# A change to a kernel

A Trainium2 kernel in raw Bass. Each change is traced through the code before it is run; then its result is given, and at the end why.

## The inputs

From the reference program:

~~~python
D_MODEL = 1024
BATCH = 1
SEQ = 512
DEPTH = 2
DEC_BATCH = 8
DEC_SEQ = 4
PAST_LEN = 512
PAGE_SIZE = 128
N_MIXERS = 2
N_ATTN_LAYERS = (DEPTH + 1) // 2
N_REC_LAYERS = DEPTH // 2
N_HEADS = 16
HEAD_DIM = D_MODEL // N_HEADS
KV_GROUPS = 2
HEADS_PER_GROUP = N_HEADS // KV_GROUPS
CMP_BLOCK = 32
CMP_STRIDE = 16
CMP_HIDDEN = 256
SEL_BLOCK = 64
SEL_TOPK = 16
WINDOW = 512
Q_BLOCK = 64
NSA_Q_COLS = N_HEADS * HEAD_DIM
NSA_KV_COLS = 6 * KV_GROUPS * HEAD_DIM
NSA_IN_COLS = NSA_Q_COLS + NSA_KV_COLS + 3 * N_HEADS
ATTN_SCALE = HEAD_DIM ** -0.5
FORCE_SCORE = 1e6
NEG_INF = -1e30
D_RNN = D_MODEL
RG_BLOCKS = 4
RG_BLOCK_DIM = D_RNN // RG_BLOCKS
RG_CONV = 4
RG_C = 8.0
D_FF = 3 * D_MODEL
FFN_CONV = 3
D_PLE = 256
ALPHA = (2 * DEPTH) ** 0.25
BETA = (8 * DEPTH) ** -0.25
LN_EPS = 1e-5
kernel_name = 'nsa_rglru_convffn_hybrid_step'
~~~

The reference program's inputs, by name, type and shape:

~~~text
x_prompt: float32 [1, 512, 1024]
x_sample: float32 [8, 4, 1024]
cache_nsa_kv: float32 [1, 40, 128, 4, 2, 64]
cache_nsa_win: float32 [1, 8, 512, 2, 2, 64]
state_rglru_h: float32 [1, 8, 1024]
state_rglru_conv: float32 [1, 8, 3, 1024]
state_ffn_conv: float32 [2, 8, 2, 6144]
page_table: int32 [8, 4]
p_prompt: float32 [2, 1, 512, 256]
p_sample: float32 [2, 8, 4, 256]
nsa_w_in: float32 [1, 1024, 1840]
nsa_w_out: float32 [1, 1024, 1024]
nsa_cmp_pe: float32 [1, 2, 32, 64]
nsa_cmp_w1: float32 [1, 2, 32, 64, 256]
nsa_cmp_b1: float32 [1, 2, 256]
nsa_cmp_w2: float32 [1, 2, 256, 64]
rg_w_in: float32 [1, 1024, 2048]
rg_conv_w: float32 [1, 4, 1024]
rg_conv_b: float32 [1, 1024]
rg_gate_a_w: float32 [1, 4, 256, 256]
rg_gate_a_b: float32 [1, 1024]
rg_gate_x_w: float32 [1, 4, 256, 256]
rg_gate_x_b: float32 [1, 1024]
rg_lambda: float32 [1, 1024]
rg_w_out: float32 [1, 1024, 1024]
ffn_w_up: float32 [2, 1024, 6144]
ffn_conv_w: float32 [2, 3, 6144]
ffn_conv_b: float32 [2, 6144]
ffn_w_down: float32 [2, 3072, 1024]
ln_mix_g: float32 [2, 1024]
ln_mix_b: float32 [2, 1024]
ln_ffn_g: float32 [2, 1024]
ln_ffn_b: float32 [2, 1024]
ple_w_proj: float32 [2, 256, 1024]
ple_w_gate: float32 [2, 1024, 1024]
~~~

## The kernel

This version passes the check below. Parts that the changes do not touch are left out, as marked.

~~~python
from contextlib import ExitStack
import numpy as np
import concourse.bass as bass
from concourse import mybir
F32 = mybir.dt.float32
F32R = mybir.dt.float32r
BF16 = mybir.dt.bfloat16
I32 = mybir.dt.int32
ALU = mybir.AluOpType
ACT = mybir.ActivationFunctionType
AX_X = mybir.AxisListType.X
P = 128
D = 1024
KT = D // P
SEQ = 512
NB, NS = 8, 4
HALF = 272
HP = 256
TOK = 2 * HALF
# ... lines 20 to 22 left out
NJ = 8
PAGES = 4
NC = 31
SCALE = HD ** -0.5
NEG = -1e30
ALPHA = 4 ** 0.25
EPS = 1e-5
FT = 24
THIRD = 8
CH = KT * P
OPW = 4624
# ... lines 34 to 42 stand in the diff
    taker, pair, bank, last_user = [], [], [], []
    piece, load_after, slot_of, turn_of, load_order = [], [], [], [], []
    turns, slot_freed = [0] * 4, [None] * 4
    where, piece_at = {}, {}
# ... lines 47 to 53 left out
    def new_piece(kind, at):
        piece.append((kind, at))
# ... lines 56 to 60 left out
    def item(who, p, its_banks, pieces):
        o = len(taker)
        taker.append(who)
        pair.append(p)
        bank.append(its_banks)
        for c in pieces:
            last_user[c] = o
        return o
    def plain(name, tiles, takers, chunks_of, pair_of=None):
# ... lines 70 to 72 left out
        for _ in range(n_chunks):
# ... lines 74 to 78 left out
        for n in range(tiles):
            p = pair_of(n) if pair_of else len(taker) % 2
            item(takers(n), p, (2 * p, 2 * p + 1), [base + c for c in chunks_of(n)])
    def crossed(name):
        first_piece[name], first_item[name] = len(piece), len(taker)
        for d in range(2):
            slots = (2, 3, next_slot(), next_slot())
            c = [chunk(slot) for slot in slots]
            if d == 0:
                load_order[-2:-2] = c[0:2]
                load_order.extend(c[2:4])
# ... lines 90 to 108 stand in the diff
    plain("w_out", 8, lambda n: "dve", one)
    for layer in (0, 1):
        if layer == 1:
# ... lines 112 to 117 left out
        for t in range(3):
            plain(f"up{layer}{t}", 16, lambda n: "act", one, lambda n: (1, 0, 2, 3)[n % 4])
            if t in CROSSED:
# ... lines 121 to 127 left out
    before = [sorted({x for b in bank[o] for x in [max((x for x in range(o) if b in bank[x]), default=None)] if x is not None})
              for o in range(len(bank))]
# ... lines 130 to 132 left out
 SLOT_OF, TURN_OF, WHERE, PIECE_AT) = plan()
N_CHUNKS, N_PIECES = len(SLOT_OF), len(PIECE)
RAWS, SLOTS, AHEAD = 2, 4, 3
def taken(o):
    return TAKER[o], sum(1 for t in TAKER[:o + 1] if t == TAKER[o])
# ... lines 138 to 150 left out
def build(nc, a, outs):
    ctx = ExitStack()
    with ctx:
        def sb(name, cols, dt=F32, parts=P):
            return ctx.enter_context(nc.sbuf_tensor(name, [parts, cols], dt))
        def sem(name):
            return ctx.enter_context(nc.semaphore(name))
# ... lines 158 to 160 left out
        HI, LO = sb("HI", SLOTS * CH, F32R), sb("LO", SLOTS * CH, F32R)
# ... lines 162 to 164 left out
        GL_AT = X_AT - 4 * OPW
        GH_AT = GL_AT - 4 * OPW
# ... lines 167 to 188 left out
        (CACHE, VM, KS, QS, KC, GT, GS, _, KT4, KR, XPR, VH_), at = carve(0, sizes)
        (_, W2, HPR, AT, _, GTC, _, HS), _ = carve(at, [128, 256, 128, 578, 30, TOK, 0, 1024])
# ... lines 191 to 199 left out
        (PB,), _ = carve(at, [2048])
# ... lines 201 to 213 left out
        LATER = [nc.alloc_sbuf_tensor_at(f"LATER{e}", [P, 96], F32, offset=GH_AT - 4 * 256 + 384 * e)[:, :] for e in range(2)]
# ... lines 215 to 219 left out
        (PP, SQ, RS, LT), at_ln = carve(0, [KT * TOK, 2 * TOK, TOK, 2 * TOK])
        at_taps = NA - (9 * U + 3 * HALF + 48 * 34)
        (EXT, CV, G1, PR_EVEN, ST, CS), _ = carve(at_taps, [4 * U, 4 * U, U, 3 * HALF, 48 * 16, 48 * 18])
        (MP, _, DELTA, PRAW), _ = carve(at_ln, [TOK, TOK, TOK, 2 * TOK])
        XS2 = over("XS2", ARENA_AT, at_ln + TOK, TOK)
        BLOCK, TRIO = 4 * P, 3 * HALF
        (TF, PR_ODD, SUMS, MORE), at_end = carve(4 * TRIO, [4 * TRIO, TOK, 2 * BLOCK, 2 * CH])
# ... lines 227 to 235 stand in the diff
        (REC, RR, VV, REXT, RCV, RTM, LAST), _ = carve(0, [KT * TOK, KT * TOK, KT * TOK, 2 * UR, UR, 2 * TOK, 8 * 36])
        GB = nc.alloc_sbuf_tensor_at("GB", [P, KT * TOK], F32, offset=GL_AT)[:, :]
        def t3(ap, n=KT):
            return ap.rearrange("p (k t) -> p k t", k=n)
        X3, PP3, REC3, RR3, VV3, GB3 = t3(X[:, :]), t3(PP), t3(REC), t3(RR), t3(VV), t3(GB)
        XH3, XL3 = t3(XH[:, 0:KT * TOK]), t3(XL[:, 0:KT * TOK])
        GH3, GL3 = t3(GH[:, 0:KT * TOK]), t3(GL[:, 0:KT * TOK])
        OPERANDS = ((XH, XL, XH3, XL3), (GH, GL, GH3, GL3))
# ... lines 244 to 254 left out
        def product_halves(p):
            if p % 2:
                return halves(PR_ODD)
            return PR_EVEN.rearrange("p (s t) -> p s t", s=3)[:, 0:3:2, :]
        def banks(o):
            b = 2 * PAIR[o]
            return PS[:, b:b + 2, 0:HALF]
# ... lines 262 to 268 stand in the diff
        act_chain, dve_chain, pool_chain = sem("act_chain"), sem("dve_chain"), sem("pool_chain")
        phase_end = sem("phase_end")
        x_back = sem("x_back")
# ... lines 272 to 296 left out
        delta_ready, x_biased = sem("delta_ready"), sem("x_biased")
# ... lines 298 to 302 left out
        prod_done = sem("prod_done")
# ... lines 304 to 313 left out
        PROD0 = (2, 2 + 24 + 8 + 2)
# ... lines 315 to 396 left out
            def did(self, ins):
                self.n += 1
                ins.then_inc(self.s, 1)
            def sync(self):
                self.eng.wait_ge(self.s, self.n)
        def wait_taken(eng, o):
            who, n = taken(o)
            eng.wait_ge(act_took if who == "act" else dve_took, n)
        def up_item(layer, m):
            return O0[f"up{layer}{m // 16}"] + m % 16
        def down_item(layer, t, n):
            return O0[f"down{layer}{t}"] + n
        def product_item(layer, t, d, step, q):
            return WHERE[f"down{layer}{t}", d, step, q]
        def product_piece(layer, t, d, step, q):
            return PIECE_AT[f"down{layer}{t}", d, step, q]
        def product_bank(o):
# ... lines 414 to 423 stand in the diff
            return FIRST_BLOCK[n]
        def at_phase(eng, n):
            eng.wait_ge(phase_end, 3 * n)
            if n == 1:
                eng.wait_ge(tr_done, 2)
            elif n == 2:
                eng.wait_ge(ot_done, 2)
            elif n == 3:
                eng.wait_ge(tile_done, O0["rec"])
        def landed(eng, c):
            eng.wait_ge(raw_landed[SLOT_OF[c]], 16 * TURN_OF[c])
        def nth(c):
            return sum(1 for kind, _ in PIECE[:c + 1] if kind == PIECE[c][0])
        def split_source(c):
            kind, at = PIECE[c]
            return SUMS if kind == "sums" else RAW_HOME[SLOT_OF[at]]
        def split_hi(act, c):
            kind, at = PIECE[c]
# ... lines 442 to 444 left out
            elif kind == "main":
                act.wait_ge(s4_summed, nth(c))
            elif kind == "sums":
                act.wait_ge(s1_summed, 2 * nth(c))
            else:
                act.wait_ge(s3_summed, nth(c))
            if c >= SLOTS:
                act.wait_ge(tile_done, LAST_USER[c - SLOTS] + 1)
            nc.scalar.activation(HI[:, s * CH:(s + 1) * CH], split_source(c), ACT.Copy).then_inc(hi_ready, 1)
        def split_lo(dve, c):
            s = c % SLOTS
            dve.wait_ge(hi_ready, c + 1)
            nc.vector.tensor_tensor(LO[:, s * CH:(s + 1) * CH], split_source(c),
                                    HI[:, s * CH:(s + 1) * CH].bitcast(F32), ALU.subtract).then_inc(lo_ready, 1)
        class Splits:
            def __init__(self, eng, fn):
                self.eng, self.fn, self.c, self.cap = eng, fn, 0, N_PIECES
            def after(self, o, more=0):
                self.upto(min((USED_UP[o] if o >= 0 else 0) + AHEAD + more, self.cap))
            def upto(self, c):
                while self.c < c:
                    if self.c < N_PIECES:
                        self.fn(self.eng, self.c)
                    self.c += 1
        block = ctx.enter_context(nc.Block())
        @block.sync
        def _(sp):
            W = a["w_stream"]
            def load(c):
                sp.dma_start(RAW_HOME[SLOT_OF[c]], W[c * P:(c + 1) * P, :]).then_inc(raw_landed[SLOT_OF[c]], 16)
# ... lines 475 to 479 left out
            for c in LOAD_ORDER[RAWS:]:
                if LOAD_AFTER[c] is not None:
                    sp.wait_ge(lo_ready, LOAD_AFTER[c] + 1)
# ... lines 483 to 506 left out
        def _(pool):
# ... lines 508 to 555 left out
            pool.wait_ge(act_took, 7)
            gsc = a["gate_scratch"]
            with nc.allow_non_contiguous_dma(reason="48 gates per sampled token, 4 bytes each"):
                for h in range(2):
                    for bs in range(4 * NS):
                        rows = gsc[h].rearrange("(b j s) r -> b s j r", b=4, j=NJ)[bs // NS, bs % NS]
                        pool.dma_start(rows, GTC[0:48, h * HALF + HP + bs:h * HALF + HP + bs + 1]).then_inc(gate_dma, 16)
# ... lines 563 to 594 left out
            def tail(layer, ph):
# ... lines 596 to 599 left out
                def first_tap(t, n):
# ... lines 601 to 610 left out
                    pool.wait_ge(prod_done, 8 * t + (PROD0[layer] + n // 2 - 1))
                    g.tensor_copy(CS[:, 144 * t + 18 * f:144 * t + 18 * f + 2], e[:, SEQ:SEQ + 2]).then_inc(pool_chain, 1)
                    g.tensor_copy(CS[:, 144 * t + 18 * f + 2:144 * t + 18 * f + 18].rearrange("p (b c) -> p b c", b=NB),
# ... lines 614 to 693 stand in the diff
                chain.n += 2 * 48
                chain.sync()
                pool.dma_start(outs["ffn_conv"][layer], CS[:, :]).then_inc(out_dma, 16)
# ... lines 697 to 708 left out
        def _(act):
# ... lines 710 to 737 left out
            for n in range(15):
                act.wait_ge(tile_done, n + 1)
# ... lines 740 to 749 left out
                elif n == 6:
                    s.activation(halves(GTC[0:48, :]), o[0:48, :, :], ACT.Sigmoid).then_inc(act_took, 1)
                else:
# ... lines 753 to 755 left out
                    chain.did(s.activation(QF[:, j, :].rearrange("p (h t) -> p h t", h=2), o[:, :, 0:HP], ACT.Copy,
                                           scale=SCALE))
# ... lines 758 to 773 left out
            def q_hi(at):
                for j in range(at, at + 4, 2):
                    for gg in range(2):
                        rows = slice(64 * gg, 64 * gg + 64)
# ... lines 778 to 888 left out
            def sample_exps(v):
                u = 64 + v
                nm, _, sm, _ = maxima(v)
# ... lines 892 to 929 left out
            def centred(idx, o0, layer=None):
                def part(k):
# ... lines 932 to 935 left out
                    if layer is not None:
                        s.activation(with_params(OPERANDS[1 - layer][0])[:, k, :, 0:HALF], halves(X3[:, k, :]), ACT.Copy,
                                     scale=par(f"ln_mg{layer}", k)).then_inc(dg_hi, 1)
                    s.activation(SQ8[k], X3[:, k, :], ACT.Square).then_inc(sq_ready, 1)
                for k in range(KT):
                    if k == 7:
                        part(7)
                    act.wait_ge(tile_done, o0 + k + 1)
                    splits.after(o0 + k)
                    if k == 2:
                        act.wait_ge(shift_done, idx + 1)
                        s.activation(halves(MP), PS[:, 4:6, 0:HALF], ACT.Copy, scale=4.0).then_inc(shift_took, 1)
# ... lines 948 to 954 left out
            def root(idx):
                act.wait_ge(v_ready, idx + 1)
                s.activation(RS, LT[:, 0:TOK], ACT.Abs_reciprocal_sqrt).then_inc(r0_ready, 1)
# ... lines 958 to 960 left out
            def tail(layer):
                if layer == 0:
                    s.activation(SMALL[:, 508:509], SMALL[:, 1:2], ACT.Copy).then_inc(mid_hi, 1)
                ah, _, ah3, _ = OPERANDS[layer]
                _, _, bh3, _ = OPERANDS[1 - layer]
                up0 = up_item(layer, 0)
                nb = 48 * layer
                def tap_source(m):
# ... lines 969 to 971 left out
                    act.wait_ge(tile_done, o + 1)
# ... lines 973 to 980 left out
                    s.activation(es[:, :, :, 2:6], src[:, :, HP:HALF].rearrange("p h (b s) -> p h b s", b=4),
                                 ACT.Identity, bias=bias).then_inc(act_took, 1)
                def gelu(p):
                    n = 2 * (p % 8)
                    act.wait_ge(ext_free, EXT0[layer] + 2 * p + 1)
                    act.wait_ge(prod_done, PROD0[layer] + p)
                    s.activation(G1[:, 0:UO], CV[:, (n % 4) * U:(n % 4) * U + UO], ACT.Gelu_apprx_tanh).then_inc(gelu_done, 1)
                def product_hi(p):
                    act.wait_ge(prod_done, PROD0[layer] + p + 1)
                    if p // 8 in CROSSED and p % 2 == 0:
                        act.wait_ge(t1_sum, 4 * crossed_before(layer, p // 8) + p % 8 // 2 + 1)
                        s.activation(bh3[:, p % 8, :], PR_EVEN[:, 0:TOK], ACT.Copy).then_inc(mid_hi, 1)
                    else:
                        s.activation(halves(bh3[:, p % 8, :]), product_halves(p), ACT.Copy).then_inc(mid_hi, 1)
                def operand_hi(t, j):
# ... lines 996 to 1006 stand in the diff
                splits.after(up0)
                tap_source(0)
# ... lines 1009 to 1020 left out
                for t in range(3):
                    for n in range(16):
# ... lines 1023 to 1025 left out
                        if t == 0 and n < 9:
                            act.wait_ge(tile_done, o + 1)
# ... lines 1028 to 1032 left out
                        if t == 0:
                            if n == 6:
                                gelu(1)
                                product_hi(1)
                            else:
                                if n in highs:
                                    product_hi(highs[n])
# ... lines 1040 to 1042 left out
                            if n >= 12:
                                for k in (2 * n - 24, 2 * n - 23):
                                    act.wait_ge(in_lo, IN_COUNT[f"ln1_{layer}"] + k + 1)
                                    s.activation(X3[:, k, :], X3[:, k, :], ACT.Identity, bias=par(f"ln_mb{layer}", k)).then_inc(x_biased, 1)
                        elif n == 15:
                            pass
                        elif n % 2:
# ... lines 1050 to 1070 stand in the diff
                idx = 2 * layer + 1
                centred(idx, down_item(layer, 2, 0))
                def proj(k):
                    o = O0[f"proj{layer}"] + k
                    act.wait_ge(tile_done, o + 1)
# ... lines 1076 to 1079 left out
                    s.activation(halves(PP3[:, k, :]), banks(o), ACT.Copy).then_inc(act_took, 1)
# ... lines 1081 to 1095 left out
                for k in range(KT):
                    o = O0[f"gate{layer}"] + k
                    if layer == 1 and k == 7:
                        act.wait_ge(y_ready, 14)
                        act.wait_ge(last_half, 1)
                        s.activation(LT[:, TOK:TOK + HALF], banks(o)[:, 0, :], ACT.Sigmoid).then_inc(last_gate, 1)
                        act.wait_ge(tile_done, o + 1)
                        s.activation(LT[:, TOK + HALF:2 * TOK], banks(o)[:, 1, :], ACT.Sigmoid).then_inc(act_took, 1)
                        continue
                    act.wait_ge(tile_done, o + 1)
                    if k >= 2:
                        act.wait_ge(y_ready, 8 * layer + k - 1)
                    s.activation(halves(LT[:, (k % 2) * TOK:(k % 2 + 1) * TOK]), banks(o), ACT.Sigmoid)\
                        .then_inc(act_took, 1)
                    splits.after(o)
                    if layer == 0:
                        act.wait_ge(y_ready, k + 1)
                        s.activation(XH3[:, k, :], X3[:, k, :], ACT.Copy).then_inc(in_hi, 1)
                        if k == 3:
                            act.wait_ge(lam_ready, 1)
                            s.activation(SMALL[:, 40:48], SMALL[:, 40:48], ACT.Exp, scale=-1.0).then_inc(sp_ready, 1)
# ... lines 1117 to 1119 left out
            for n in range(8):
                o = O0["rec"] + n
                act.wait_ge(tile_done, o + 1)
# ... lines 1123 to 1201 left out
        def _(dve):
# ... lines 1203 to 1251 left out
            def q_lo(at):
                for j in range(at, at + 4, 2):
                    for gg in range(2):
                        dve.wait_ge(q_split, j + gg + 1)
                        rows, other = slice(64 * gg, 64 * gg + 64), slice(64 - 64 * gg, 128 - 64 * gg)
# ... lines 1257 to 1279 left out
            for n in range(8):
# ... lines 1281 to 1283 left out
                if n % 2:
# ... lines 1285 to 1288 left out
                    rows = lambda ap: ap.rearrange("p (r c) -> p r c", c=32)
# ... lines 1290 to 1305 left out
                if n == 3:
                    q_lo(0)
                    dve.wait_ge(w2_took, 1)
                    for gg in range(2):
                        rows = slice(64 * gg, 64 * gg + 64)
# ... lines 1311 to 1321 left out
                if n == 5:
                    dve.wait_ge(qk_hi, 4)
                    for gg in range(2):
                        rows = slice(64 * gg, 64 * gg + 64)
# ... lines 1326 to 1430 left out
            def sample_max(x):
                u = 64 + x
                nm, nm2, _, _ = maxima(x)
# ... lines 1434 to 1458 left out
            def sample_scales(x):
                _, _, sums, sc = maxima(x)
# ... lines 1461 to 1468 left out
            def sample_sum(x):
                hb, gg = x // 2, x % 2
                _, _, _, sc = maxima(x)
# ... lines 1472 to 1518 left out
            def residual(o, k, scale):
                dve.wait_ge(tile_done, o + 1)
                dve.wait_ge(dve_took, taken(o)[1] - 1)
                v.scalar_tensor_tensor(out=halves(X3[:, k, :]), in0=halves(X3[:, k, :]), scalar=scale,
                                       in1=banks(o), op0=ALU.mult, op1=ALU.add).then_inc(dve_took, 1)
# ... lines 1524 to 1658 left out
            def tail(layer):
                _, _, ah3, al3 = OPERANDS[layer]
                ah, al = OPERANDS[layer][0:2]
                _, _, bh3, bl3 = OPERANDS[1 - layer]
# ... lines 1663 to 1720 left out
                def product(p):
# ... lines 1722 to 1727 left out
                    if p >= 2:
                        thirds = crossed_before(layer, (p - 2) // 8) + ((p - 2) // 8 in CROSSED)
                        pairs = 4 * thirds - (3 - (p - 2) % 8 // 2 if (p - 2) // 8 in CROSSED else 0)
                        dve.wait_ge(t_sum, 3 * pairs)
                    chain.did(v.tensor_tensor(out[:, :, 0:HP], G1[:, 0:SEQ].rearrange("p (h t) -> p h t", h=2),
                                              cv[:, 0:SEQ].rearrange("p (h t) -> p h t", h=2), ALU.mult))
                    v.tensor_tensor(out[:, :, HP:HALF].rearrange("p h (b s) -> p h b s", b=4),
                                    seqs(G1), seqs(CV[:, (n % 4) * U:(n % 4 + 1) * U]), ALU.mult).then_inc(prod_done, 1)
                def product_lo(p):
                    dve.wait_ge(mid_hi, MID_COUNT[f"ffn{layer}"] + p + 1)
                    dve.wait_ge(prod_done, PROD0[layer] + p + 1)
                    if p // 8 in CROSSED and p % 2 == 0:
                        sub_lo(bl3[:, p % 8, :], PR_EVEN[:, 0:TOK], bh3[:, p % 8, :], mid_lo)
                    else:
                        sub_lo(halves(bl3[:, p % 8, :]), product_halves(p), halves(bh3[:, p % 8, :]), mid_lo)
                def operand_lo(t, j):
# ... lines 1744 to 1792 stand in the diff
                            splits.after(up0 + lead[n])
                        taps(16 * t + n)
                        if n == 15 and t in CROSSED:
# ... lines 1796 to 1824 stand in the diff
                centred(idx, down_item(layer, 2, 0), 1.0)
                for k in range(2):
# ... lines 1827 to 1858 left out
                for k in range(KT):
                    o = O0[f"gate{layer}"] + k
                    lt = LT[:, (k % 2) * TOK:(k % 2 + 1) * TOK]
                    if layer == 1 and k == 7:
                        for h, (gate, at, done) in enumerate(((last_gate, 1, y_half), (act_took, taken(o)[1], y_ready))):
# ... lines 1864 to 1866 left out
                            v.scalar_tensor_tensor(out=half(X3[:, k, :], h), in0=half(X3[:, k, :], h),
                                                   scalar=par(f"ln_fb{layer}", k), in1=half(PP3[:, k, :], h),
                                                   op0=ALU.add, op1=ALU.add).then_inc(done, 1)
                        continue
                    dve.wait_ge(act_took, taken(o)[1])
# ... lines 1872 to 1897 left out
            for n in range(8):
# ... lines 1899 to 1916 left out
                for h in range(2):
                    rows = RCV[:, SEQ + 3 + 28 * h:SEQ + 31 + 28 * h].rearrange("p (b c) -> p b c", b=4)[:, :, 0:4]
# ... lines 1919 to 2018 left out
        def _(pe):
            mm, tr = nc.tensor.matmul, nc.tensor.transpose
# ... lines 2021 to 2066 left out
            for n in range(8):
# ... lines 2068 to 2074 left out
                for m in range(8):
                    for w, parts in ((wt(HI, c, m), (h_, l_)), (wt(LO, c, m), (h_,))):
                        for x in parts:
                            first, last = m == 0 and x is h_ and len(parts) == 2, m == 7 and len(parts) == 1
# ... lines 2079 to 2196 left out
            def other_scores(x):
                hb, gg = x // 2, x % 2
                rows = slice(64 * gg, 64 * gg + 64)
# ... lines 2200 to 2331 left out
            def tail(layer):
# ... lines 2333 to 2335 left out
                def operand(step, j):
                    if step in ("p1", "p2", "p3", "p5"):
                        h = 1 if step in ("p3", "p5") else 0
                        at = slice(h * HALF, (h + 1) * HALF)
                        k = 2 * j + (1 if step in ("p2", "p3") else 0)
                        return bh3[:, k, at], bl3[:, k, at]
                    at = j * TRIO + {"p6": 0, "p7": 1, "p4": 2}[step] * HALF
                    return TH[:, at:at + HALF], TL[:, at:at + HALF]
                def one_product(t, d, step, q, js=range(4)):
                    o, c = product_item(layer, t, d, step, q), product_piece(layer, t, d, step, q)
                    if js[0] == 0:
                        ready(o, c)
                    for j in js:
                        if step in ("p1", "p2", "p3", "p5"):
                            pe.wait_ge(mid_lo, 8 * t + mid0 + 2 * j + (2 if step in ("p2", "p3") else 1))
                        else:
                            pe.wait_ge(t_lo, 4 * crossed_before(layer, t) + j + 1)
                        at = (c % SLOTS) * CH + (q * BLOCK + j * P if step == "p5" else
# ... lines 2354 to 2362 stand in the diff
                for t in range(3):
                    up = O0[f"up{layer}{t}"], C0[f"up{layer}{t}"]
                    for n in range(16):
# ... lines 2366 to 2368 left out
                        elif m == 3:
# ... lines 2370 to 2376 left out
                    if t in CROSSED:
                        one_product(t, 0, "p1", 0)
                        one_product(t, 0, "p1", 1)
# ... lines 2380 to 2387 stand in the diff
                        continue
                    o0, c0 = O0[f"down{layer}{t}"], C0[f"down{layer}{t}"]
                    for n, ks in ((0, range(7)), (1, range(4)), (0, (7,)), (1, range(4, 8))):
# ... lines 2391 to 2554 left out
~~~

## The check

Each version is built for the chip and then run in the instruction-level simulator with its race detector on. The run must end, and the outputs must be finite and agree with the reference within bounds. A version can fail by a data race, a semaphore race, a deadlock, NaN or inf, wrong values, a read of memory that it has not written, or a refusal by the build. The simulator fills memory that was never written with NaN and refuses most reads of bytes that still belong to an earlier tile.

## Change 1, to the kernel above

~~~diff
--- before.py
+++ after.py
@@ -34,9 +34,13 @@
 OPR = OPW // 8
 CUT = 288
 IN_TILES = ["kcmp", "vcmp", "ksel", "vsel", "kwin", "vwin", "gate"] + ["q"] * 8
-CROSSED = (0, 1)
-STEPS = (("p1", 0), ("p1", 1), ("p2", 0), ("p2", 1), ("p3", 0), ("p3", 1), ("p5", 0), ("p5", 1),
-         ("p6", 0), ("p6", 1), ("p7", 0), ("p4", 0), ("p7", 1), ("p4", 1))
+CROSSED = (1,)
+STEPS = (("p1", 0), ("p1", 1), ("p2", 0), ("p2", 1), ("p5", 0), ("p5", 1), ("p6", 0), ("p6", 1),
+         ("p3", 0), ("p7", 0), ("p7", 1), ("p3", 1), ("p4", 0), ("p4", 1))
+SUM_OF = {"p1": 0, "p6": 0, "p7": 0, "p4": 0, "p2": 1, "p5": 2, "p3": 2}
+OPENS = ("p1", "p2", "p5")
+SUM_BANKS = (((2, 3), (0, 1), (4, 5)), ((6, 7), (0, 1), (2, 3)))
+INTO = {"p1": (0, 0), "p2": (0, 0), "p5": (1, 1), "p6": (0, 1), "p3": (0, 1), "p7": (1, 1), "p4": (1, 0)}
 PIECE_OF = {"p1": "first", "p2": "first", "p3": "main", "p6": "main", "p5": "sums", "p7": "lower", "p4": "lower"}
 def plan():
     first_piece, first_item, first_chunk = {}, {}, {}
@@ -90,19 +94,18 @@
             else:
                 load_order.extend((c[0], c[2], c[1], c[3]))
             at = {}
-            for kind, pairs in (("first", (0, 1)), ("main", (0, 1)), ("sums", (None,)), ("lower", (0, 1))):
+            for kind, pairs in (("first", (0, 1)), ("sums", (None,)), ("main", (0, 1)), ("lower", (0, 1))):
                 for q in pairs:
                     at[kind, q] = new_piece(kind, None if q is None else c[2 * q + (kind == "lower")])
                     if kind == "main":
                         slot_freed[slots[2 * q]] = at[kind, q]
                     elif kind == "lower":
                         slot_freed[slots[2 * q + 1]] = at[kind, q]
-            for i, (step, q) in enumerate(STEPS):
+            for step, q in STEPS:
                 kind = PIECE_OF[step]
                 x = at[kind, None if kind == "sums" else q]
                 piece_at[name, d, step, q] = x
-                where[name, d, step, q] = item("act" if step == "p1" else "dve", None,
-                                               ((2, 3, 0, 1, 4, 5, 6, 7)[(14 * d + i) % 8],), [x])
+                where[name, d, step, q] = item("dve", None, (SUM_BANKS[d][SUM_OF[step]][q],), [x])
     one = lambda n: [n]
     plain("w_in", 15, lambda n: "act", one)
     plain("cmp", 8, lambda n: "dve" if n % 2 else "act", one)
@@ -227,9 +230,6 @@
         assert at_end <= at_taps, (at_end, at_taps)
         TH, TL = over("TH", ARENA_AT, 0, 4 * TRIO), over("TL", ARENA_AT, 4 * TRIO, 4 * TRIO)
         RAW_HOME = [RAW[:, 0:CH], RAW[:, CH:2 * CH], MORE[:, 0:CH], MORE[:, CH:2 * CH]]
-        SPARE = [nc.alloc_sbuf_tensor_at(f"SPARE{i}", [P, HALF], F32, offset=GH_AT + 4 * ((i - 2) * OPW + KT * TOK))[:, :]
-                 for i in range(4)]
-        FIRST_SUM, SECOND_SUM = (SPARE[0], SPARE[2]), (SPARE[1], SPARE[3])
         SQ8 = [PP[:, k * TOK:(k + 1) * TOK] for k in range(KT)]
         EV = (SQ[:, 0:TOK], SQ[:, TOK:2 * TOK])
         XSUM_ = LT[:, TOK:2 * TOK]
@@ -262,7 +262,7 @@
         raw_landed = [sem(f"raw_landed{i}") for i in range(4)]
         s1_summed, s2_summed, s3_summed, s4_summed = (sem("s1_summed"), sem("s2_summed"), sem("s3_summed"),
                                                       sem("s4_summed"))
-        t1_sum, t_sum, t_hi, t_lo, x_added = sem("t1_sum"), sem("t_sum"), sem("t_hi"), sem("t_lo"), sem("x_added")
+        t1_sum, t_sum, t_hi, t_lo = sem("t1_sum"), sem("t_sum"), sem("t_hi"), sem("t_lo")
         hi_ready, lo_ready = sem("hi_ready"), sem("lo_ready")
         tile_done = sem("tile_done")
         act_took, dve_took = sem("act_took"), sem("dve_took")
@@ -414,10 +414,7 @@
             return PS[:, BANK[o][0], 0:HALF]
         def x_half(k, h):
             return X3[:, k, h * HALF:(h + 1) * HALF]
-        sums_split_at = ((8, 11, 13), (5, 9, 13), (5, 9, 13))
-        X_ORDER = ((0, 0, 0), (1, 0, 0), (0, 0, 1), (1, 0, 1), (0, 1, 1), (0, 1, 0), (1, 1, 1), (1, 1, 0))
-        def x_added_by(layer, t, d, q, row, h):
-            return max(0, 8 * (2 * crossed_before(layer, t) + d) + X_ORDER.index((q, row, h)) + 1)
+        sums_split_at = (5, 9, 13)
         def crossed_before(layer, t):
             return len(CROSSED) * layer + sum(1 for x in CROSSED if x < t)
         def transposed(n):
@@ -614,80 +611,9 @@
                                   es[:, :, 4:6]).then_inc(pool_chain, 1)
                     g.tensor_scalar(cv, e[:, 0:UO], par(f"conv{layer}", col), par(f"conv{layer}", col + 3), ALU.mult, ALU.add)\
                         .then_inc(tap0_done, 1)
-                def second_less_first(t, j):
-                    done = 4 * crossed_before(layer, t) + j
-                    pool.wait_ge(prod_done, PROD0[layer] + 8 * t + 2 * j + 1)
-                    g.tensor_tensor(PR_EVEN[:, HALF:2 * HALF], PR_EVEN[:, 2 * HALF:3 * HALF], PR_EVEN[:, 0:HALF], ALU.subtract)\
-                        .then_inc(t1_sum, 1)
-                    pool.wait_ge(t1_sum, done + 1)
-                def operand_sums(t, j):
-                    done = 3 * (4 * crossed_before(layer, t) + j)
-                    at = lambda i: TF[:, j * TRIO + i * HALF:j * TRIO + (i + 1) * HALF]
-                    pool.wait_ge(prod_done, PROD0[layer] + 8 * t + 2 * j + 2)
-                    g.tensor_tensor(at(0), PR_ODD[:, HALF:TOK], PR_EVEN[:, HALF:2 * HALF], ALU.subtract).then_inc(t_sum, 1)
-                    g.tensor_tensor(at(1), PR_ODD[:, HALF:TOK], PR_EVEN[:, 2 * HALF:3 * HALF], ALU.subtract).then_inc(t_sum, 1)
-                    pool.wait_ge(t_sum, done + 1)
-                    g.tensor_tensor(at(2), at(0), PR_ODD[:, 0:HALF], ALU.subtract).then_inc(t_sum, 1)
-                def rows(t, d, q):
-                    upper = RAW_HOME[SLOT_OF[PIECE[product_piece(layer, t, d, "p1", q)][1]]]
-                    lower = RAW_HOME[SLOT_OF[PIECE[product_piece(layer, t, d, "p7", q)][1]]]
-                    return [r.rearrange("p (k e c) -> p e k c", k=4, e=2) for r in (upper, lower)]
-                def pairs_before(t, d, q):
-                    return 4 * crossed_before(layer, t) + 2 * d + q
-                def s1(t, d, q):
-                    upper, lower = rows(t, d, q)
-                    landed(pool, PIECE[product_piece(layer, t, d, "p7", q)][1])
-                    if d or t or layer:
-                        name = (layer, t, 0) if d else (layer, t - 1, 1) if t else (layer - 1, CROSSED[-1], 1)
-                        pool.wait_ge(lo_ready, product_piece(*name, "p5", 0) + 1)
-                    g.tensor_tensor(SUMS[:, q * BLOCK:(q + 1) * BLOCK].rearrange("p (k c) -> p k c", k=4), lower[:, 0], lower[:, 1],
-                                    ALU.add).then_inc(s1_summed, 1)
-                def s3(t, d, q):
-                    upper, lower = rows(t, d, q)
-                    landed(pool, PIECE[product_piece(layer, t, d, "p1", q)][1])
-                    g.tensor_tensor(lower[:, 0], upper[:, 0], lower[:, 0], ALU.subtract).then_inc(s3_summed, 1)
-                def s2(t, d, q):
-                    upper, _ = rows(t, d, q)
-                    pool.wait_ge(lo_ready, product_piece(layer, t, d, "p1", q) + 1)
-                    pool.wait_ge(s1_summed, pairs_before(t, d, q) + 1)
-                    g.tensor_tensor(upper[:, 0], SUMS[:, q * BLOCK:(q + 1) * BLOCK].rearrange("p (k c) -> p k c", k=4), upper[:, 0],
-                                    ALU.subtract).then_inc(s2_summed, 1)
-                def s4(t, d, q):
-                    upper, _ = rows(t, d, q)
-                    pool.wait_ge(s2_summed, pairs_before(t, d, q) + 1)
-                    g.tensor_tensor(upper[:, 1], upper[:, 1], upper[:, 0], ALU.subtract).then_inc(s4_summed, 1)
-                def next_sums(t):
-                    s1(t, 1, 0)
-                    s3(t, 1, 0)
-                    s2(t, 1, 0)
-                    s4(t, 1, 0)
-                    s1(t, 1, 1)
-                    s3(t, 1, 1)
-                    s2(t, 1, 1)
-                    s4(t, 1, 1)
                 for t in range(3):
                     for n in range(16):
                         first_tap(t, n)
-                        if t not in CROSSED:
-                            continue
-                        if n % 4 == 2:
-                            second_less_first(t, n // 4)
-                        elif n and n % 4 == 0:
-                            operand_sums(t, n // 4 - 1)
-                        if n == 12:
-                            s1(t, 0, 0)
-                            s3(t, 0, 0)
-                        elif n == 13:
-                            s2(t, 0, 0)
-                            s4(t, 0, 0)
-                            s1(t, 0, 1)
-                        elif n == 14:
-                            s3(t, 0, 1)
-                            s2(t, 0, 1)
-                            s4(t, 0, 1)
-                    if t in CROSSED:
-                        operand_sums(t, 3)
-                        next_sums(t)
                     if t == CROSSED[-1]:
                         pool.wait_ge(lo_ready, product_piece(layer, t, 1, "p4", 0) + 1)
                         pool.dma_start(PRAW[:, :], a["p"][layer]).then_inc(p_landed, 16)
@@ -996,11 +922,6 @@
                     done = 4 * crossed_before(layer, t) + j
                     act.wait_ge(t_sum, 3 * done + 3)
                     s.activation(TH[:, j * TRIO:(j + 1) * TRIO], TF[:, j * TRIO:(j + 1) * TRIO], ACT.Copy).then_inc(t_hi, 1)
-                def first_product(t, d, q):
-                    o = product_item(layer, t, d, "p1", q)
-                    act.wait_ge(tile_done, o + 1)
-                    act.wait_ge(x_added, x_added_by(layer, t, d - 1, q, 1, 0))
-                    s.activation(FIRST_SUM[q], product_bank(o), ACT.Copy).then_inc(act_took, 1)
                 delta(2 * layer)
                 root(2 * layer)
                 hi = lambda k: normal_hi(2 * layer, k, ah3, in_hi, par(f"ln_mb{layer}", k))
@@ -1050,21 +971,19 @@
                             gelu(8 * t + n // 2)
                         elif n:
                             product_hi(8 * t + n // 2 - 1)
-                        if t in CROSSED and n in sums_split_at[t]:
-                            operand_hi(t, sums_split_at[t].index(n))
-                    if t not in CROSSED:
-                        product_hi(8 * t + 7)
-                        continue
-                    for d in range(2):
-                        first_product(t, d, 0)
-                        first_product(t, d, 1)
-                        if d == 0:
-                            product_hi(8 * t + 7)
-                        for step, q in STEPS[2:]:
-                            o = product_item(layer, t, d, step, q)
-                            splits.upto(IN_A_ROW[o] + SLOTS)
-                            if d == 0 and step == "p2" and q == 0:
-                                operand_hi(t, 3)
+                        if t in CROSSED and n in sums_split_at:
+                            operand_hi(t, sums_split_at.index(n))
+                    product_hi(8 * t + 7)
+                    if t in CROSSED:
+                        for d in range(2):
+                            for step, q in STEPS:
+                                splits.upto(IN_A_ROW[product_item(layer, t, d, step, q)] + SLOTS)
+                                if (d, step, q) == (0, "p1", 1):
+                                    operand_hi(t, 3)
+                    elif t < 2:
+                        for n in range(8):
+                            act.wait_ge(tile_done, down_item(layer, t, n) + 1)
+                            splits.after(down_item(layer, t, n))
                 chain.n += 48
                 act.wait_ge(p_landed, 16 * (layer + 1))
                 s.activation(ah[:, 0:2 * TOK], PRAW, ACT.Copy).then_inc(ph_ready, 1)
@@ -1744,49 +1663,60 @@
                     dve.wait_ge(t_hi, 4 * crossed_before(layer, t) + j + 1)
                     at = slice(j * TRIO, (j + 1) * TRIO)
                     sub_lo(TL[:, at], TF[:, at], TH[:, at], t_lo)
-                def into_x(t, d, q, row, h, o, last=True, sign=ALU.add):
+                def second_less_first(t, j):
+                    dve.wait_ge(prod_done, PROD0[layer] + 8 * t + 2 * j + 1)
+                    v.tensor_tensor(PR_EVEN[:, HALF:2 * HALF], PR_EVEN[:, 2 * HALF:3 * HALF], PR_EVEN[:, 0:HALF], ALU.subtract)\
+                        .then_inc(t1_sum, 1)
+                def operand_sums(t, j):
+                    at = lambda i: TF[:, j * TRIO + i * HALF:j * TRIO + (i + 1) * HALF]
+                    dve.wait_ge(prod_done, PROD0[layer] + 8 * t + 2 * j + 2)
+                    dve.wait_ge(t1_sum, 4 * crossed_before(layer, t) + j + 1)
+                    v.tensor_tensor(at(0), PR_ODD[:, HALF:TOK], PR_EVEN[:, HALF:2 * HALF], ALU.subtract).then_inc(t_sum, 1)
+                    v.tensor_tensor(at(1), PR_ODD[:, HALF:TOK], PR_EVEN[:, 2 * HALF:3 * HALF], ALU.subtract).then_inc(t_sum, 1)
+                    dve.wait_ge(t_sum, 3 * (4 * crossed_before(layer, t) + j) + 1)
+                    v.tensor_tensor(at(2), PR_ODD[:, 0:HALF], at(0), ALU.subtract).then_inc(t_sum, 1)
+                def rows(t, d, q):
+                    upper = RAW_HOME[SLOT_OF[PIECE[product_piece(layer, t, d, "p1", q)][1]]]
+                    lower = RAW_HOME[SLOT_OF[PIECE[product_piece(layer, t, d, "p7", q)][1]]]
+                    return [r.rearrange("p (k e c) -> p e k c", k=4, e=2) for r in (upper, lower)]
+                def sums_of_rows(q):
+                    return SUMS[:, q * BLOCK:(q + 1) * BLOCK].rearrange("p (k c) -> p k c", k=4)
+                def pairs_before(t, d, q):
+                    return 4 * crossed_before(layer, t) + 2 * d + q
+                def s1_s3(t, d, q):
+                    upper, lower = rows(t, d, q)
+                    landed(dve, PIECE[product_piece(layer, t, d, "p7", q)][1])
+                    if d or crossed_before(layer, t):
+                        name = (layer, t, 0) if d else (layer, CROSSED[CROSSED.index(t) - 1], 1) if t != CROSSED[0] else \
+                            (layer - 1, CROSSED[-1], 1)
+                        dve.wait_ge(lo_ready, product_piece(*name, "p5", 0) + 1)
+                    v.tensor_tensor(sums_of_rows(q), lower[:, 0], lower[:, 1], ALU.add).then_inc(s1_summed, 1)
+                    landed(dve, PIECE[product_piece(layer, t, d, "p1", q)][1])
+                    dve.wait_ge(s1_summed, pairs_before(t, d, q) + 1)
+                    v.tensor_tensor(lower[:, 0], upper[:, 0], lower[:, 0], ALU.subtract).then_inc(s3_summed, 1)
+                def s2_s4(t, d, q):
+                    upper, _ = rows(t, d, q)
+                    dve.wait_ge(lo_ready, product_piece(layer, t, d, "p1", q) + 1)
+                    dve.wait_ge(s3_summed, pairs_before(t, d, q) + 1)
+                    v.tensor_tensor(upper[:, 0], sums_of_rows(q), upper[:, 0], ALU.subtract).then_inc(s2_summed, 1)
+                    dve.wait_ge(s2_summed, pairs_before(t, d, q) + 1)
+                    v.tensor_tensor(upper[:, 1], upper[:, 1], upper[:, 0], ALU.subtract).then_inc(s4_summed, 1)
+                touched = set()
+                def one_product(t, d, step, q):
+                    o = product_item(layer, t, d, step, q)
+                    row, h = INTO[step]
                     k = 4 * d + 2 * q + row
                     if t == 0:
                         dve.wait_ge(x_biased, KT * layer + k + 1)
-                    else:
-                        dve.wait_ge(x_added, 16 * crossed_before(layer, t))
-                    ins = v.scalar_tensor_tensor(out=x_half(k, h), in0=x_half(k, h), scalar=1.0 if t else ALPHA,
-                                                 in1=product_bank(o), op0=ALU.mult, op1=sign)
-                    if last:
-                        ins.then_inc(dve_took, 1)
-                    else:
-                        chain.did(ins)
-                def one_product(t, d, step, q):
-                    o = product_item(layer, t, d, step, q)
-                    bank, a_, b_ = product_bank(o), FIRST_SUM[q], SECOND_SUM[q]
+                    scale = 1.0 if t or (k, h) in touched else ALPHA
+                    touched.add((k, h))
                     dve.wait_ge(tile_done, o + 1)
-                    if step == "p2":
-                        into_x(t, d, q, 0, 0, o)
-                    elif step == "p3":
-                        into_x(t, d, q, 0, 1, o)
-                    elif step == "p5":
-                        wait_taken(dve, product_item(layer, t, d, "p1", q))
-                        dve.wait_ge(x_added, x_added_by(layer, t, d - 1, q, 1, 1))
-                        v.tensor_tensor(b_, a_, bank, ALU.add).then_inc(dve_took, 1)
-                    elif step == "p6":
-                        wait_taken(dve, product_item(layer, t, d, "p5", q))
-                        chain.did(v.tensor_tensor(b_, b_, bank, ALU.add))
-                        dve.wait_ge(x_added, x_added_by(layer, t, d, q, 0, 0))
-                        v.tensor_tensor(a_, a_, bank, ALU.add).then_inc(dve_took, 1)
-                    elif step == "p7":
-                        into_x(t, d, q, 1, 1, o, last=False)
-                        wait_taken(dve, product_item(layer, t, d, "p6", q))
-                        v.tensor_tensor(a_, a_, bank, ALU.add).then_inc(dve_took, 1)
-                    else:
-                        into_x(t, d, q, 1, 0, o, sign=ALU.subtract)
-                def x_add(t, d, step, q):
-                    row, h, what = {"p2": (0, 0, FIRST_SUM), "p6": (0, 1, SECOND_SUM), "p7": (1, 1, SECOND_SUM),
-                                    "p4": (1, 0, FIRST_SUM)}[step]
-                    if step == "p2":
-                        wait_taken(dve, product_item(layer, t, d, "p1", q))
-                    wait_taken(dve, product_item(layer, t, d, step, q))
-                    at = x_half(4 * d + 2 * q + row, h)
-                    v.tensor_tensor(at, at, what[q], ALU.add).then_inc(x_added, 1)
+                    if (step, q) == ("p1", 0):
+                        dve.wait_ge(dve_took, taken(o)[1] - 1)
+                    elif step not in OPENS or step == "p2":
+                        wait_taken(dve, product_item(layer, t, d, {"p2": "p1", "p6": "p1", "p3": "p6", "p7": "p5", "p4": "p7"}[step], q))
+                    v.scalar_tensor_tensor(out=x_half(k, h), in0=x_half(k, h), scalar=scale, in1=product_bank(o), op0=ALU.mult,
+                                           op1=ALU.add).then_inc(dve_took, 1)
                 for t in range(3):
                     for n in range(16):
                         if t == 0 and n in lead:
@@ -1796,29 +1726,42 @@
                             product(8 * t + 7)
                         if t or n >= 9:
                             splits.after(up_item(layer, 16 * t + n), more=1 if t in CROSSED and n >= 12 else 0)
-                        if n == 15 and t in CROSSED:
-                            pass
-                        elif n % 2:
+                        if n % 2 and not (n == 15 and t in CROSSED):
                             product(8 * t + n // 2)
-                        elif n:
+                        elif n and n % 2 == 0:
                             product_lo(8 * t + n // 2 - 1)
-                        if t in CROSSED and n in sums_split_at[t]:
-                            operand_lo(t, sums_split_at[t].index(n))
+                        if t not in CROSSED:
+                            continue
+                        if n % 4 == 1:
+                            second_less_first(t, n // 4)
+                        elif n % 4 == 3:
+                            operand_sums(t, n // 4)
+                        if n in sums_split_at:
+                            operand_lo(t, sums_split_at.index(n))
+                        if n in (12, 13):
+                            s1_s3(t, 0, n - 12)
+                        elif n == 14:
+                            s2_s4(t, 0, 0)
                     product_lo(8 * t + 7)
-                    if t not in CROSSED:
-                        continue
-                    for d in range(2):
-                        done = product_item(layer, t, d, "p1", 1)
-                        for step, q in STEPS[2:]:
-                            one_product(t, d, step, q)
-                            if step in ("p2", "p6", "p7", "p4"):
-                                x_add(t, d, step, q)
-                            splits.upto(IN_A_ROW[done] + SLOTS)
-                            done = product_item(layer, t, d, step, q)
-                            if d == 0 and step == "p3" and q == 1:
-                                operand_lo(t, 3)
-                        splits.upto(IN_A_ROW[done] + SLOTS)
-                dve.wait_ge(x_added, 16 * len(CROSSED) * (layer + 1))
+                    if t in CROSSED:
+                        s2_s4(t, 0, 1)
+                        for d in range(2):
+                            for step, q in STEPS:
+                                if (d, step, q) == (0, "p1", 1):
+                                    operand_lo(t, 3)
+                                one_product(t, d, step, q)
+                                if (d, step, q) == (0, "p3", 1):
+                                    s1_s3(t, 1, 1)
+                                splits.upto(IN_A_ROW[product_item(layer, t, d, step, q)] + SLOTS)
+                                if (d, step, q) == (0, "p7", 1):
+                                    s1_s3(t, 1, 0)
+                                elif d == 0 and step == "p4":
+                                    s2_s4(t, 1, q)
+                    elif t < 2:
+                        for n in range(8):
+                            dve.wait_ge(x_biased, KT * layer + n + 1)
+                            residual(down_item(layer, t, n), n, 1.0 if t else ALPHA)
+                            splits.after(down_item(layer, t, n))
                 dve.wait_ge(ph_ready, layer + 1)
                 sub_lo(al[:, 0:2 * TOK], PRAW, ah[:, 0:2 * TOK], pl_ready)
                 idx = 2 * layer + 1
@@ -2354,9 +2297,9 @@
                                                  (2 * j + (1 if step in ("p2", "p3", "p4") else 0)) * P)
                         w = slice(at, at + P)
                         xh, xl = operand(step, j)
-                        mm(product_bank(o), HI[:, w], xh, start=j == 0, stop=False)
-                        mm(product_bank(o), HI[:, w], xl, start=False, stop=False)
-                        ins = mm(product_bank(o), LO[:, w], xh, start=False, stop=j == 3)
+                        mm(product_bank(o), HI[:, w], xh, start=j == 0 and step in OPENS, stop=False, skip_group_check=True)
+                        mm(product_bank(o), HI[:, w], xl, start=False, stop=False, skip_group_check=True)
+                        ins = mm(product_bank(o), LO[:, w], xh, start=False, stop=j == 3, skip_group_check=True)
                     if js[-1] == 3:
                         ins.then_inc(tile_done, 1)
                 pe.wait_ge(gb_ready, 2 * layer + 2)
@@ -2380,8 +2323,7 @@
                         for js in (range(3), range(3, 4)):
                             one_product(t, 0, "p2", 0, js)
                             one_product(t, 0, "p2", 1, js)
-                            one_product(t, 0, "p3", 0, js)
-                        for step, q in STEPS[5:]:
+                        for step, q in STEPS[4:]:
                             one_product(t, 0, step, q)
                         for step, q in STEPS:
                             one_product(t, 1, step, q)
~~~

### Trace

1. The hunks, in order.
- Plan: `CROSSED = (1,)`, new `STEPS`, `SUM_OF`, `OPENS`, `SUM_BANKS`, `INTO`. Piece order becomes first, sums, main, lower. Every product's taker is "dve", with banks from `SUM_BANKS`.
- `SPARE`, `FIRST_SUM` and `SECOND_SUM` go, and so does semaphore `x_added`. `sums_split_at` becomes one tuple.
- Pool loses `second_less_first`, `operand_sums` and s1 to s4. `first_tap` and the PRAW load stay.
- ACT loses `first_product` and gains a plain branch for t = 0.
- DVE gains the Pool work, a `one_product` that adds into X, and residuals for t = 0.
- PE: `start` only for `OPENS`, `skip_group_check=True`, new order.

2. Is the algebra intact? Sum 0 holds p1, then +p6, +p7, +p4. Sum 1 holds p2; sum 2 holds p5, then +p3. `INTO` gives (0,0) = p1 + p2, (0,1) = (p1+p6) + (p5+p3), (1,1) = p5 + (p1+p6+p7), and (1,0) = p1+p6+p7+p4. The old p4 was subtracted. The third operand is now `PR_ODD[:, 0:HALF], at(0), ALU.subtract`, the negated one, so addition is right. The Winograd form holds.

3. PSUM accumulation. `start=j == 0 and step in OPENS` clears bits in banks 2,3 / 0,1 / 4,5 for d=0 and 6,7 / 0,1 / 2,3 for d=1. Each bank holds one open group: d=1 p5 opens bank 2 only after d=0 p4 q=0, its last user. The Trainium skill says that a matmul without first_mm adds where the bit is set, that DVE reads leave bits alone, and that a synchronised read in mid-group is allowed. p6 therefore adds onto p1.

4. Can PE write a bank that DVE still reads? `before` names the last item in the bank. For p6 q=0, bank 2, that is p1 q=0, taker "dve"; for p7 it is p6, for p4 it is p7, for p3 it is p5. The body of `ready` is left out, but it is the unchanged mechanism fed with this list. For d=0, the previous users of banks 2,3 / 0,1 / 4,5 are up items 12, 13 and 14; for d=1, banks 6,7 follow item 15. All are in the list.

5. X read-modify-write on DVE. p1 q=0 waits `taken(o)[1] - 1`, so every earlier residual or product has completed. p1 q=1 and p5 touch halves no later instruction has written. p2 waits for p1 in (0,0), p3 for p6 in (0,1), p7 for p5 in (1,1). p4 is the sole writer of (1,0). The t=2 residual waits for all earlier takes, which replaces the removed `x_added` wait.

6. t=0 is now plain. `residual(..., ALPHA)` waits for `x_biased >= KT*layer+n+1`, which ACT signals at n = 12 to 15. DVE issues product(7) at n=15 through the odd branch, then `product_lo(7)`. ACT issues `product_hi(7)` after the loop. bh3 is rewritten at t=1 only from products of up1 tiles, which PE issues after down0; the Trainium skill states that matmuls complete in program order.

7. Operand sums on DVE. At t=1, n=1, product(8) is followed by `second_less_first(1,0)`, waiting for `prod_done` PROD0+9. At n=2, `product_lo(8)` waits for ACT, which waits for `t1_sum` 1. At n=3, product(9) then `operand_sums` waits PROD0+10 and `t1_sum` 1; its third instruction waits `t_sum` 1 for at(0). At n=5, product(10) waits `t_sum >= 3`, already issued. At n=15, product(15) is issued before the splits and `operand_sums(1,3)`. In layer 1, product(2) has thirds=1, pairs=4, and waits 12, the total of layer 0. ACT's `operand_hi` at 5, 9, 13 needs `t_sum` 3, 6, 9, from n=3, 7, 11.

8. Do the splits deadlock around d=0? Let U be the first up1 piece. first0, first1, sums, main0, main1, lower0, lower1 are U+16 to U+22. With `more=1`, n=12 reaches U+16, n=13 U+17, n=14 U+18 (sums). Its hi waits `s1_summed >= 2`, from `s1_s3` at n=12 and 13, earlier on DVE. n=15 reaches U+19 (main0), needing `s4_summed` 1 from `s2_s4(t,0,0)` at n=14, whose `lo_ready` wait is for U+16. main1 comes at p2 q=0, after `s2_s4(t,0,1)`. At n=13 the q=1 lower chunk needs its raw slot free of an up piece at most U+15, already split.

9. HI/LO slots. Last users within d=0 are items 2, 3, 5, 8, 11, 12, 13 for the seven pieces. main1 takes first0's slot after item 2, needed at item 7. lower0 takes first1's after 3, needed at 9. lower1 takes sums' after 5, needed at 10. No cycle.

10. d=1 preparation. After p7 q=1, `s1_s3(t,1,0)` needs chunks whose slots main0 and lower0 freed; both splits preceded item 9. At p3 q=1, `s1_s3(t,1,1)` needs main1 and lower1, already split; it comes before that item's `splits.upto`. Item 12 reaches the new sums, whose s1 counts are issued. Item 13 reaches the new main0, whose s4 came from `s2_s4(t,1,0)` after item 12. SUMS is guarded by the d=0 sums `lo_ready`; layer 1 names (0,1,1), which exists.

11. In-place row hazards. s2 overwrites upper[:,0] after `lo_ready` of first and `s3_summed`, so split and s3 have read it. s3 overwrites lower[:,0] after `s1_summed`. s4 waits for s2. Counts are `pairs_before + 1`, from 1 to 4 in layer 0 and 5 to 8 in layer 1, in issue order.

12. Memory reuse. TF starts at 4·TRIO and TL is the same range, so `sub_lo` is in place, as the layout intends. PRAW (8704 to 9792) overlaps MORE (8096 to 10144). The Pool load waits for lower q=0 of d=1, later than main q=0, so slots 2 and 3 are finished. The sync-queue lines guarding MORE between layers are left out and unchanged.

13. PE order: p1 pair, p2 with js 0 to 2 then 3 for both q, then `STEPS[4:]`. `tile_done` rises in item order. p2 j=3 needs `product_lo(15)`, issued before `s2_s4(t,0,1)`. p6 j=3 needs `operand_lo(t,3)`, issued by DVE before p1 q=1 and fed by ACT at the same item.

14. Weighing: no fault follows from the printed lines. The riskiest new access is p6 adding into bank 2 after DVE read p1 there, closed by `before` and by `start` being limited to `OPENS`. The residual risk lies in left-out code for slots 2 and 3 and the plain down0 path. The forecast is a pass.

Verdict before the run: it passes the check (chance of passing: 84 in 100).

### Result

The version passed the check.

## Why change 1 passed

A near version deadlocked:

~~~text
DeadlockException: Deadlock detected!
simulate(): machine quiescent with 12 timeline(s) still parked — deadlock:
  Core 0: DVE waits for ACT, ACT waits for DVE.
  Core 0: DVE is stuck at I-7068 (TensorTensor, kernel.py:454): hi_ready (Sem112) is 73 and must be >= 74. ACT I-4009 (Activation, kernel.py:450) would add 1, but comes 1 instruction after I-4008, where ACT is stuck; 161 more instructions would add to it.
  Core 0: ACT is stuck at I-4008 (EventSemaphore, just before kernel.py:450): s1_summed (Sem104) is 1 and must be >= 2. DVE I-7078 (TensorTensor, kernel.py:1693) would add 1, but comes 6 instructions after I-7068, where DVE is stuck; 6 more instructions would add to it.
[cut]
~~~

From that version to this one:

~~~diff
--- before.py
+++ after.py
@@ -1739,9 +1739,8 @@
                         if n in sums_split_at:
                             operand_lo(t, sums_split_at.index(n))
-                        if n == 12:
-                            s1_s3(t, 0, 0)
+                        if n in (12, 13):
+                            s1_s3(t, 0, n - 12)
                         elif n == 14:
                             s2_s4(t, 0, 0)
-                            s1_s3(t, 0, 1)
                     product_lo(8 * t + 7)
                     if t in CROSSED:
@@ -1752,13 +1751,11 @@
                                     operand_lo(t, 3)
                                 one_product(t, d, step, q)
+                                if (d, step, q) == (0, "p3", 1):
+                                    s1_s3(t, 1, 1)
                                 splits.upto(IN_A_ROW[product_item(layer, t, d, step, q)] + SLOTS)
                                 if (d, step, q) == (0, "p7", 1):
                                     s1_s3(t, 1, 0)
-                                elif (d, step, q) == (0, "p3", 1):
-                                    s2_s4(t, 1, 0)
-                                elif (d, step, q) == (0, "p4", 0):
-                                    s1_s3(t, 1, 1)
-                                elif (d, step, q) == (0, "p4", 1):
-                                    s2_s4(t, 1, 1)
+                                elif d == 0 and step == "p4":
+                                    s2_s4(t, 1, q)
                     elif t < 2:
                         for n in range(8):
~~~

The easiest place to break was the cycle between ACT and DVE over the row sums, once DVE made them itself. ACT splits the "sums" piece only after `act.wait_ge(s1_summed, 2 * nth(c))`, so both q halves must be summed first. On DVE, `split_lo` of that piece waits for `hi_ready`, so both `s1` instructions must precede it.

At t=1 the splits run before the row sums within each n. With `more=1` they reach first0 at n=12, first1 at 13 and sums at 14. Here `if n in (12, 13):` calls `s1_s3(t, 0, n - 12)`, so `s1_summed` reaches 2 before n=14.

The near version called `s1_s3(t, 0, 1)` at n=14, after that split. Its message fits: with one piece per tile, and eight for down0, whose plan line is left out, layer 0's up1 has pieces 55 to 70, first 71 and 72, sums 73. DVE waits for `hi_ready` 74. ACT waits for `s1_summed` 2 and sees 1. The missing increment is a DVE `TensorTensor` 6 instructions behind the stuck one.

The second hunk applies the same order to d=1: `s1_s3(t, 1, 1)` now precedes the `splits.upto` of ("p3", 1), where before it followed that of ("p4", 0). That site was likely a second cycle, not run. The rule comes from the code and the message: an in-order engine cannot wait, even through another engine, on its own later increment.

On a chip. No chip run of this version is shown, and a pass in the simulator leaves that open.

The trace in hindsight. Step 8 decided it: it placed the sums split at n=14 and found both `s1_s3` calls at n=12 and 13, which is exactly what the near version lacked. Step 10 did the same for d=1, by placing the second call before that item's `splits.upto`. The reach of the splits in steps 8 to 10 rested on the left-out `USED_UP` and `IN_A_ROW`; the message's piece 73 confirms it at n=14 only. Step 4 rested on the left-out body of `ready`, and step 12 on left-out sync-queue lines. The pass settles these for the simulator, as well as the residual doubt about slots 2 and 3 and the plain down0 path.

To carry over. When work moves onto an in-order engine that also runs look-ahead splits, check that every increment the other engine needs for a split is issued before this engine's own wait for that split, counting all increments when the threshold is two per piece.
